# A change to a kernel

A Trainium2 kernel in Tile. Each change is traced through the code before it is run; then its result is given, and at the end why.

## The inputs

From the reference program:

~~~python
D_MODEL = 1024
BATCH = 1
SEQ = 1024
DEPTH = 1
HEAD_DIM = 64
NSA_HEADS = 8
NSA_KV = 2
NSA_GROUP = NSA_HEADS // NSA_KV
CMP_LEN = 32
CMP_STRIDE = 16
CMP_HIDDEN = 256
SEL_BLOCK = 64
SEL_TOPN = 8
SEL_Q_BLOCK = 64
NSA_WINDOW = 512
SWA_HEADS = 8
SWA_KV = 2
SWA_GROUP = SWA_HEADS // SWA_KV
SWA_WINDOW = 128
Q_BLOCK = 128
ROPE_THETA = 10000.0
LN_EPS = 1e-5
NEG_INF = -1e30
FORCE_SCORE = 1e9
NSA_WIDTH = NSA_HEADS * HEAD_DIM
SWA_WIDTH = SWA_HEADS * HEAD_DIM
NSA_KV_WIDTH = NSA_KV * HEAD_DIM
SWA_KV_WIDTH = SWA_KV * HEAD_DIM
DEEPNORM_ALPHA = (2 * DEPTH) ** 0.25
DEEPNORM_BETA = (8 * DEPTH) ** -0.25
IN_SPLITS = [NSA_WIDTH,
             2 * NSA_KV_WIDTH,
             2 * NSA_KV_WIDTH,
             2 * NSA_KV_WIDTH,
             3 * NSA_HEADS,
             NSA_WIDTH,
             SWA_WIDTH,
             2 * SWA_KV_WIDTH,
             SWA_WIDTH,
             2 * D_MODEL]
IN_WIDTH = sum(IN_SPLITS)
_drawn_inputs = setup_inputs
def setup_inputs(seed: int = 0) -> dict:
    key = jax.random.key(seed)
    ks = jax.random.split(key, 20)
    nrm = lambda k, shape, s: jax.random.normal(k, shape, jnp.float32) * s
    L = DEPTH
    x = jax.random.normal(ks[0], (BATCH, SEQ, D_MODEL), jnp.float32)
    c = jax.random.normal(ks[1], (BATCH, D_MODEL), jnp.float32)
    positions = (jnp.arange(SEQ, dtype=jnp.int32)[None, :]
                 + jax.random.randint(ks[2], (BATCH, 1), 0, 1024, dtype=jnp.int32))
    return {
        'x': x,
        'c': c,
        'positions': positions,
        'w_ada': nrm(ks[3], (L, D_MODEL, 3 * D_MODEL), 0.5 * D_MODEL ** -0.5),
        'b_ada': nrm(ks[4], (L, 3 * D_MODEL), 0.01),
        'w_in': nrm(ks[5], (L, D_MODEL, IN_WIDTH), D_MODEL ** -0.5),
        'cmp_pos_k': nrm(ks[6], (L, CMP_LEN, HEAD_DIM), 0.02),
        'cmp_w1_k': nrm(ks[7], (L, CMP_LEN * HEAD_DIM, CMP_HIDDEN), (CMP_LEN * HEAD_DIM) ** -0.5),
        'cmp_w2_k': nrm(ks[8], (L, CMP_HIDDEN, HEAD_DIM), CMP_HIDDEN ** -0.5),
        'cmp_pos_v': nrm(ks[9], (L, CMP_LEN, HEAD_DIM), 0.02),
        'cmp_w1_v': nrm(ks[10], (L, CMP_LEN * HEAD_DIM, CMP_HIDDEN), (CMP_LEN * HEAD_DIM) ** -0.5),
        'cmp_w2_v': nrm(ks[11], (L, CMP_HIDDEN, HEAD_DIM), CMP_HIDDEN ** -0.5),
        'sinks': nrm(ks[12], (L, SWA_HEADS), 0.5),
        'w_up_a': nrm(ks[13], (L, NSA_WIDTH, D_MODEL), DEEPNORM_BETA * NSA_WIDTH ** -0.5),
        'w_up_b': nrm(ks[14], (L, SWA_WIDTH, D_MODEL), DEEPNORM_BETA * SWA_WIDTH ** -0.5),
        'w_out': nrm(ks[15], (L, D_MODEL, D_MODEL), DEEPNORM_BETA * D_MODEL ** -0.5),
        'ln_g': 1.0 + nrm(ks[16], (L, D_MODEL), 0.01),
        'ln_b': nrm(ks[17], (L, D_MODEL), 0.01),
    }
def setup_inputs(seed=0):
    import zlib
    import numpy as np
    out = dict(_drawn_inputs(seed))
    spreads = {}
    factors = {'c': 3.258,
     'w_ada': 3.476,
     'b_ada': 8.0,
     'w_in': 3.229,
     'cmp_pos_k': 8.0,
     'cmp_w1_k': 8.0,
     'cmp_w2_k': 8.0,
     'cmp_pos_v': 49.325,
     'cmp_w1_v': 8.0,
     'cmp_w2_v': 8.0,
     'sinks': 200.0,
     'w_up_a': 4.79,
     'w_up_b': 4.254,
     'w_out': 3.147,
     'ln_g': 197.415,
     'ln_b': 192.958}
    for name, (base, spread) in spreads.items():
        noise = np.random.default_rng([zlib.crc32(name.encode()), seed]).standard_normal(out[name].shape)
        drawn = base * np.exp(spread * noise) if base else spread * noise
        out[name] = __import__('jax').numpy.asarray(drawn.astype(out[name].dtype))
    for name, factor in factors.items():
        out[name] = (out[name] * factor).astype(out[name].dtype)
    return out
~~~

## The kernel

This version passes the check below. Parts that the changes do not touch are left out, as marked.

~~~python
import math
from contextlib import ExitStack
import concourse.bass as bass
import concourse.tile as tile
from concourse import mybir
F32 = mybir.dt.float32
F32R = mybir.dt.float32r
BF = mybir.dt.bfloat16
F16 = mybir.dt.float16
I32 = mybir.dt.int32
AF = mybir.ActivationFunctionType
OP = mybir.AluOpType
AX = mybir.AxisListType
PSUM = bass.MemoryType.PSUM
DRAM = bass.MemoryType.DRAM
D = 1024
S = 1024
NT = 8
KT = 8
IN_W = 5144
OFF_QA, OFF_KVC, OFF_KVW, OFF_ZA, OFF_QB, OFF_KVB, OFF_ZB, OFF_GM = 0, 512, 1024, 1304, 1816, 2328, 2584, 3096
NEG = -1e30
LN_EPS = 1e-5
ALPHA = 2.0 ** 0.25
POFF = math.log(16.0)
TINY = 1.1754943508222875e-38
TWO_PI = 6.283185307179586
# ... lines 28 to 34 stand in the diff
class Layer:
    def __init__(self, ctx, tc, ins, out, dbg=None):
        self.tc, self.nc, self.I, self.out, self.dbg = tc, tc.nc, ins, out, dbg or {}
# ... lines 38 to 44 stand in the diff
    def pool(self, name, bufs=1, space=None, side=None):
        kw = dict(name=name, bufs=bufs, reuse_waits="tile")
        if space is not None:
            kw["space"] = space
        if side is not None:
            kw["side"] = side
        cm = self.tc.tile_pool(**kw)
        p = cm.__enter__()
        return p, cm
    def close(self, cm):
        cm.__exit__(None, None, None)
# ... lines 56 to 62 stand in the diff
                                base=0, channel_multiplier=-1)
        self.idr = c.tile([128, 128], F32R, name="idr")
        nc.vector.tensor_copy(self.idr, self.idf)
        self.mk = c.tile([128, 640], F32, name="mk")
        nc.gpsimd.memset(self.mk, 0.0)
        nc.gpsimd.affine_select(self.mk[:, 0:128], self.mk[:, 128:256], pattern=[[1, 128]], compare_op=OP.is_gt,
                                fill=NEG, base=0, channel_multiplier=-1)
        nc.gpsimd.affine_select(self.mk[:, 512:640], self.mk[:, 128:256], pattern=[[-1, 128]], compare_op=OP.is_ge,
                                fill=NEG, base=0, channel_multiplier=1)
        self.mkt = c.tile([128, 2, 128], F32, name="mkt")
        nc.gpsimd.affine_select(self.mkt[:, 0], self.mk[:, 128:256], pattern=[[1, 128]], compare_op=OP.is_ge,
                                fill=NEG, base=0, channel_multiplier=-1)
        nc.gpsimd.affine_select(self.mkt[:, 1], self.mk[:, 128:256], pattern=[[-1, 128]], compare_op=OP.is_gt,
                                fill=NEG, base=0, channel_multiplier=1)
# ... lines 77 to 85 left out
        for hf in range(2):
            p = slice(64 * hf, 64 * hf + 64)
            f = self.forced[p]
            nc.gpsimd.affine_select(f, f, pattern=[[-2, NT], [1, 16]], compare_op=OP.is_ge, fill=0.0, base=1 - hf,
                                    channel_multiplier=0)
            l = self.late[p]
            nc.gpsimd.affine_select(l, l, pattern=[[2, NT], [-1, 16]], compare_op=OP.is_ge, fill=NEG, base=hf,
# ... lines 93 to 100 stand in the diff
                                channel_multiplier=64)
        nc.gpsimd.affine_select(r80, ones, pattern=[[0, 1024]], compare_op=OP.is_equal, fill=0.0, base=-80,
                                channel_multiplier=1)
        nc.vector.tensor_tensor(self.es, b1, r80, op=OP.add)
        self.ew = c.tile([128, 128], F32R, name="ew")
        nc.gpsimd.affine_select(r80[:, :128], ones[:, :128], pattern=[[0, 128]], compare_op=OP.is_equal, fill=0.0,
                                base=-81, channel_multiplier=1)
        nc.vector.tensor_copy(self.ew, r80[:, :128])
    def tables(self):
        nc, c, su = self.nc, self.c, self.su
        pi = su.tile([8, 128], I32, name="pos_i")
        nc.sync.dma_start(pi, self.I["positions"].rearrange("a (t p) -> (a t) p", p=128))
        pf = su.tile([8, 128], F32, name="pos_f")
        nc.vector.tensor_copy(pf, pi)
        ps = self.ps.tile([128, 512], F32, name="b", tag="b")
        nc.tensor.transpose(ps[:, :8], pf, self.idf[:8, :8])
        pos = su.tile([128, 8], F32, name="pos")
        nc.vector.tensor_copy(pos, ps[:, :8])
# ... lines 119 to 125 stand in the diff
        n = scr[:, 1]
        magic = 12582912.0
        nc.vector.tensor_scalar(n, ang, 1.0 / TWO_PI, magic, op0=OP.mult, op1=OP.add)
        nc.vector.tensor_scalar(n, n, magic, None, op0=OP.subtract)
        r = scr[:, 2].rearrange("p a b -> p (a b)")
        nf, af = n.rearrange("p a b -> p (a b)"), ang.rearrange("p a b -> p (a b)")
        nc.vector.scalar_tensor_tensor(r, nf, -C1_2PI, af, op0=OP.mult, op1=OP.add)
        nc.vector.scalar_tensor_tensor(r, nf, -C2_2PI, r, op0=OP.mult, op1=OP.add)
        nc.vector.scalar_tensor_tensor(r, nf, -C3_2PI, r, op0=OP.mult, op1=OP.add)
        lim = 3.1415925
        nc.vector.tensor_scalar(r, r, lim, -lim, op0=OP.min, op1=OP.max)
        ab = scr[:, 3].rearrange("p a b -> p (a b)")
        nc.vector.scalar_tensor_tensor(ab, r, -1.0, r, op0=OP.mult, op1=OP.max)
        self.cos = c.tile([128, 8, 32], F32, name="cos")
        self.sin = c.tile([128, 8, 32], F32, name="sin")
        self.nsin = c.tile([128, 8, 32], F32, name="nsin")
        hp = su.tile([128, 1], F32, name="half_pi")
        nc.gpsimd.memset(hp, math.pi / 2)
        nc.scalar.activation(self.sin.rearrange("p a b -> p (a b)"), r, AF.Sin)
        nc.scalar.activation(self.cos.rearrange("p a b -> p (a b)"), ab, AF.Sin, bias=hp, scale=-1.0)
        nc.vector.tensor_scalar(self.nsin, self.sin, -1.0, None, op0=OP.mult)
        self.dump("cos", self.cos)
        self.dump("sin", self.sin)
    def w_in_src(self, col, n):
        w = self.I["w_in"].rearrange("l d c -> (l d) c")
        return lambda k: w[k * 128:(k + 1) * 128, col:col + n]
    def load_w(self, src, k, n, rawp, wp, eng):
        nc = self.nc
        raw = rawp.tile([128, n], F32, name="raw", tag="raw")
        nc.sync.dma_start(raw, src(k))
        if n <= 256:
            hl = wp.tile([128, 2, n], F32R, name="whl", tag="w")
            h, l = hl[:, 0, :], hl[:, 1, :]
        else:
            h = wp.tile([128, n], F32R, name="wh", tag="w")
            l = wp.tile([128, n], F32R, name="wl", tag="w")
        nc.scalar.copy(h, raw)
        eng.tensor_tensor(l, raw, h.bitcast(F32), op=OP.subtract)
        return h, l
    def proj(self, ps, t, w, ks=range(KT), first=0, last=KT - 1):
        tok = slice(t * 128, t * 128 + 128)
        for k in ks:
            h, l = w[k]
            self.mm(ps, self.uH[:, k, tok], h, k == first, False)
            self.mm(ps, self.uH[:, k, tok], l, False, False)
            self.mm(ps, self.uL[:, k, tok], h, False, k == last)
# ... lines 172 to 193 left out
    def k_evac(self, ps, kt, t0, n=2):
        nc = self.nc
        pb = ps.bitcast(F32).rearrange("p g i t -> p g (i t)")
        cols = slice(t0 * 128, (t0 + n) * 128)
        w = n * 128
# ... lines 199 to 212 stand in the diff
        crow = su.tile([8, 128], F32, name="crow")
        nc.sync.dma_start(crow, I["c"].rearrange("a (k p) -> (a k) p", p=128))
        brow = su.tile([16, 128], F32, name="brow")
# ... lines 216 to 225 stand in the diff
        nc.scalar.activation(csg, crow, AF.Sigmoid)
        nc.vector.tensor_tensor(csg, csg, crow, op=OP.mult)
        nc.tensor.transpose(ps[:, 0:8], csg, self.idf[:8, :8])
        nc.tensor.transpose(ps[:, 8:24], brow, self.idf[:16, :16])
        self.ccol = c.tile([128, 8], F32, name="ccol")
# ... lines 231 to 282 stand in the diff
        for i in range(2):
            nc.vector.bn_stats(st[:, i, :], x[:, i * 512:(i + 1) * 512])
        mv = p.tile([128, 2], F32, name="lnmv", tag="lnmv", bufs=3)
        nc.vector.bn_aggr(mv, st)
        rs = p.tile([128, 4], F32, name="lnrs", tag="lnrs", bufs=3)
        a, r, ve, o = (rs[:, i:i + 1] for i in range(4))
        nc.scalar.activation(a, mv[:, 1:2], AF.Sqrt, bias=self.eps)
        nc.vector.tensor_scalar(ve, mv[:, 1:2], LN_EPS, None, op0=OP.add)
        nc.vector.reciprocal(r, a)
        nc.vector.scalar_tensor_tensor(a, r, ve, r, op0=OP.mult, op1=OP.mult)
        nc.vector.tensor_scalar(a, a, -0.5, 1.5, op0=OP.mult, op1=OP.add)
        nc.vector.tensor_tensor(o, r, a, op=OP.mult)
        return mv, o
# ... lines 296 to 316 stand in the diff
            for g in range(2):
                for r in range(2):
                    nc.scalar.copy(self.kv2[r * 64:r * 64 + 64, :, g, (t - 1) * 64:(t + 1) * 64],
                                   src[g * 64:g * 64 + 64, :, :, r])
# ... lines 321 to 348 stand in the diff
                nc.gpsimd.tensor_copy(dst.rearrange("p (a b) -> p a b", a=8),
                                      self.ew.bitcast(F32)[64:128, None, :].to_broadcast([64, 8, 128]))
            else:
                nc.gpsimd.tensor_copy(dst, self.es.bitcast(F32)[64:128, :])
    def compress(self, cp, hp):
        nc, I = self.nc, self.I
        for v, nm in enumerate("kv"):
            prow = cp.tile([16, 128], F32, name="prow", tag="prow")
            nc.sync.dma_start(prow, I["cmp_pos_" + nm].rearrange("l (i r) d -> (l i) (r d)", r=2))
# ... lines 358 to 361 left out
            w2 = cp.tile([128, 2, 128], F32, name="w2", tag="w2")
# ... lines 363 to 367 left out
            for g in range(2):
                src = rawap(self.kv2, (v * 2 + g) * 512, [[1, 16], [8, 63]])
# ... lines 370 to 424 left out
        for _ in b:
            pass
class Att:
    def __init__(self, L, side, qo, work, psp):
        self.L, self.side, self.qo, self.w, self.p = L, side, qo, work, psp
# ... lines 430 to 432 left out
        self.qbt = []
# ... lines 434 to 441 left out
    def C(self, u):
        L, nc, w, p = self.L, self.nc, self.w, self.p
        g, qt = u
        st = self.U[u] = {}
        q = self.qo[:, qt, g * 256:(g + 1) * 256].rearrange("p (h d) -> p h d", h=4)
        qat = w.tile([128, 4, 2, 64], F32R, name="qat", tag="qat")
        qbt = st["qbt"] = self.qbt[self.n % 2]
        self.n += 1
# ... lines 450 to 456 stand in the diff
            nc.tensor.transpose(tr[:, h, :], qat[:, h].rearrange("p a d -> p (a d)"), L.idr)
        qa = st["qa"] = w.tile([128, 512], F32R, name="qa", tag="qa", bufs=3)
        nc.scalar.copy(qa, tr.bitcast(F32).rearrange("p h t -> p (h t)"))
        yield 0.25
        if self.side != "a":
            return
        sc = p.tile([128, 4, 64], F32, name="ms", tag="ms")
        for h in range(4):
            self.L.mm(sc[:, h, :], qa.bitcast(F32)[:, h * 128:h * 128 + 128], L.kcd[:, g, :], True, True)
# ... lines 466 to 499 left out
        tp = p.tile([128, 2, 128], F32, name="ms", tag="ms")
# ... lines 501 to 505 left out
        oc = p.tile([128, 4, 64], F32, name="ms", tag="ms")
# ... lines 507 to 519 left out
        L, nc, w, p = self.L, self.nc, self.w, self.p
        g, qt = u
        st = self.U[u]
        qa, qbt = st["qa"], st["qbt"]
# ... lines 524 to 526 left out
        for bi, (br, kts) in enumerate(brs):
# ... lines 528 to 560 left out
        m = w.tile([128, 4, 2], F32, name="mm", tag="mm", bufs=2)
        nc.vector.tensor_reduce(m, mx, axis=AX.X, op=OP.max)
# ... lines 563 to 570 left out
        tr = p.tile([128, 4, 128], F32R, name="ms", tag="ms")
# ... lines 572 to 576 left out
    def score(self, u, br, kt):
        L, nc, w, p = self.L, self.nc, self.w, self.p
        g, qt = u
        st = self.U[u]
        ps = p.tile([128, 512], F32, name="st", tag="st")
        cols = slice(kt * 128, kt * 128 + 128)
# ... lines 583 to 593 left out
        pl = w.tile([128, 512], F16, name="pl", tag="pl", bufs=3)
# ... lines 595 to 597 left out
        eng.tensor_tensor(pl, e, ph, op=OP.subtract)
        return ph, pl
    def weigh(self, u, br, kt, first, last, av, ph, pl):
        L = self.L
        g = u[0]
        v = L.V[br][:, kt, g, :]
        for h in range(4):
            b, i = divmod(h, 2)
# ... lines 606 to 612 stand in the diff
        a = w.tile([128, 4, VW], F32, name="avs", tag="avs")
        nc.scalar.copy(a.rearrange("p (b i) c -> p b (i c)", b=2), av[:, :, :2 * VW])
# ... lines 615 to 629 stand in the diff
            nc.gpsimd.tensor_tensor(q, q, s, op=OP.add)
        else:
# ... lines 632 to 644 stand in the diff
            for dt in gen:
                feed(dt)
        steps = []
        for u in units:
            for bi, (br, kts) in enumerate(self.branches(u)):
                for kt in kts:
                    steps.append((u, bi, br, kt, kt == kts[0], kt == kts[-1]))
# ... lines 652 to 656 left out
        cs, ms = {}, {}
# ... lines 658 to 682 left out
        av = None
# ... lines 684 to 687 left out
        emitted = {}
        for i in range(len(steps)):
            u, bi, br, kt, fst, lst = steps[i]
# ... lines 691 to 693 left out
            while si <= min(i + look, len(steps) - 1):
                su = steps[si][0]
                finish(ms, self.M, su)
                emitted[si] = self.score(su, steps[si][2], steps[si][3])
                si += 1
                feed(0.43)
            if ui + 1 < len(units):
                part(ms, self.M, units[ui + 1], k, n)
            if ui + 2 < len(units):
# ... lines 703 to 709 stand in the diff
            if k == n:
                if ui + 1 < len(units):
                    finish(ms, self.M, units[ui + 1])
                if ui + 2 < len(units):
                    finish(cs, self.C, units[ui + 2])
                self.U.pop(u)
        if fill is not None:
            for _ in fill:
                pass
def run_layer(L):
    tc, nc, I = L.tc, L.nc, L.I
    w_in = I["w_in"].rearrange("l d c -> (l d) c")
    L.c, c_cm = L.pool("const")
    pu, pu_cm = L.pool("u")
    L.uH = pu.tile([128, KT, S], F32R, name="uH")
    L.uL = pu.tile([128, KT, S], F32R, name="uL")
    L.gts = L.c.tile([128, NT, 24], F32, name="gts")
    L.sink = L.c.tile([128, 8], F32, name="sink")
# ... lines 728 to 785 stand in the diff
        src = L.w_in_src(col + g * 256, 256)
        w = [L.load_w(src, k, 256, rawp, wp, nc.gpsimd if k % 2 else nc.vector) for k in range(KT)]
        yield 0
        for t in range(NT):
            a = psp.tile([128, 512], F32, name="pj", tag="pj")
            for k in range(KT):
                L.proj(a[:, :256], t, w, ks=[k])
                yield 0.33
            raw = tp.tile([128, 4, 64], F32, name="qraw", tag="kraw")
            nc.scalar.copy(raw.rearrange("p h d -> p (h d)"), a[:, :256])
            L.rope(dst[:, t, g * 256:(g + 1) * 256].rearrange("p (h d) -> p h d", h=4), raw, 4, t, tp, nc.vector)
    def gm_block(b, wp, rawp, tp, psp):
        src = w_in[:, OFF_GM + b * 128:OFF_GM + b * 128 + 128].rearrange("(k p) c -> p k c", p=128)
        w = []
        for hf in range(2):
            raw = rawp.tile([128, 4, 128], F32, name="raw", tag="raw")
# ... lines 802 to 824 left out
        wk, wk_cm = L.pool("work", 1)
        ps, ps_cm = L.pool(psn, 1, space=PSUM)
        class PP:
            B = dict(st=2, ms=3, av=1, pj=1)
            def tile(self, shape, dt, name=None, tag=None):
                return ps.tile(shape, dt, name=name, tag=tag, bufs=self.B[tag])
        return wk, wk_cm, PP(), ps_cm
    def w_pools():
        wp, a = L.pool("w2", 10, side="right")
        rp, b = L.pool("w2raw", 3, side="right")
        return wp, rp, (b, a)
    wp, rp, w_cms = w_pools()
    wk, wk_cm, psp, ps_cm = side_pools("ps2")
    for _ in q_chunk(OFF_QA, 0, L.oa, wp, rp, wk, psp):
# ... lines 839 to 841 left out
    fill = chain(q1, *[gm_block(b, wp, rp, wk, psp) for b in range(10)])
    def before(u):
        if u[0] == 1:
            for _ in q1:
                pass
    A.run([(g, t) for g in range(2) for t in range(NT)], fill, before)
    L.dump("oa", L.oa)
    for cm in (ps_cm, wk_cm) + w_cms + (pk_cm,):
        L.close(cm)
    ob, ob_cm = L.pool("ob", side="right")
# ... lines 852 to 858 stand in the diff
    class TR3:
        def tile(self, shape, dt, name=None, tag=None):
            return psp.tile(shape, dt, name=name, tag="ms")
    for t in range(NT):
# ... lines 863 to 872 stand in the diff
    q1 = q_chunk(OFF_QB, 1, L.ob, wp, rp, wk, psp)
    fill = chain(q1, *[gm_block(b, wp, rp, wk, psp) for b in range(10, 16)])
    B.run([(g, t) for g in range(2) for t in range(NT)], fill, before, ratio=1.5)
    L.dump("ob", L.ob)
    for cm in (ps_cm, wk_cm, pk_cm) + w_cms:
        L.close(cm)
    py, py_cm = L.pool("y")
    yH = py.tile([128, 8, S], F32R, name="yH")
    yL = py.tile([128, 8, S], F32R, name="yL")
    wp, rp, w_cms = w_pools()
    wk, wk_cm = L.pool("work2", 2, side="right")
    ps, ps_cm = L.pool("ps4", 4, space=PSUM)
    def z_chunk(o, col, c, f0):
        src = L.w_in_src(col + c * 256, 256)
# ... lines 887 to 896 left out
    def y_trans(o, c, f0):
        for f in range(2):
            for th in range(2):
                tp = ps.tile([128, 512], F32, name="yt", tag="yt")
# ... lines 901 to 903 left out
                cols = slice(th * 512, th * 512 + 512)
# ... lines 905 to 911 left out
    for _ in prev:
        pass
    L.dump("y", yH.bitcast(F32))
    L.dump("ya", L.oa)
    for cm in (ps_cm, wk_cm) + w_cms + (ob_cm, oa_cm):
        L.close(cm)
    pg, pg_cm = L.pool("gateb", side="right")
    gateb = pg.tile([128, D], F32, name="gateb")
    wp, wp_cm = L.pool("w5", 10, side="right")
# ... lines 921 to 936 stand in the diff
        for i, nm in enumerate("ab"):
            raw = rp.tile([128, 4, 128], F32, name="raw", tag="raw")
            nc.sync.dma_start(raw, I["w_up_" + nm].rearrange("l (k p) c -> (l p) k c", p=128)[:, :, j * 128:j * 128 + 128])
            h = wp.tile([128, 4, 128], F32R, name="wh", tag="w")
            l = wp.tile([128, 4, 128], F32R, name="wl", tag="w")
            nc.scalar.copy(h, raw)
            nc.gpsimd.tensor_tensor(l, raw, h.bitcast(F32), op=OP.subtract)
            ws.append((h, l))
# ... lines 945 to 948 left out
        for th in range(2):
            tok = slice(th * 512, th * 512 + 512)
            for i in range(2):
                a = ps.tile([128, 512], F32, name="up", tag=f"up{i}")
                h, l = ws[i]
                for k in range(4):
                    y = i * 4 + k
                    L.mm(a, h[:, k, :], yH[:, y, tok], k == 0, False)
                    L.mm(a, l[:, k, :], yH[:, y, tok], False, False)
                    L.mm(a, h[:, k, :], yL[:, y, tok], False, k == 3)
                nc.vector.tensor_tensor(sg[i][:, tok], a, sg[i][:, tok], op=OP.mult)
            m = wk.tile([128, 512], F32, name="mg", tag="mg")
# ... lines 961 to 974 stand in the diff
    wp, wp_cm = L.pool("w6", 20, side="right")
    rp, rp_cm = L.pool("w6raw", 4, side="right")
    fo, fo_cm = L.pool("final")
    ps, ps_cm = L.pool("ps6", 4, space=PSUM)
    x = I["x"].rearrange("a (t p) d -> (a t) p d", p=128)
    o = L.out.rearrange("a (t p) d -> (a t) p d", p=128)
    z = fo.tile([128, NT, D], F32, name="z")
    lg = fo.tile([128, D], F32, name="lg")
    lb = fo.tile([128, D], F32, name="lb")
    wo = I["w_out"].rearrange("l d c -> (l d) c")
    for n in range(2):
        cols = slice(n * 512, n * 512 + 512)
# ... lines 987 to 993 left out
        for t in range(NT):
# ... lines 995 to 999 left out
            if n == 1:
                mv, rstd = L.ln_stats(z[:, t, :], fo)
                r = fo.tile([128, D], F32, name="res", tag="res", bufs=2)
                nc.vector.tensor_scalar(r, z[:, t, :], mv[:, 0:1], rstd, op0=OP.subtract, op1=OP.mult)
                nc.vector.tensor_tensor(r, r, lg, op=OP.mult)
                nc.gpsimd.tensor_tensor(r, r, lb, op=OP.add)
                nc.sync.dma_start(o[t], r)
    for cm in (ps_cm, fo_cm, rp_cm, wp_cm, pg_cm, pu_cm, c_cm):
        L.close(cm)
def layer_kernel(tc, *aps, dbg=None):
# ... lines 1010 to 1016 stand in the diff
        'cmp_pos_v', 'cmp_w1_v', 'cmp_w2_v', 'sinks', 'w_up_a', 'w_up_b', 'w_out', 'ln_g', 'ln_b']
_OUTS = [((1, 1024, 1024), 'float32')]
def kernel(**inputs):
    import numpy as _np
    import concourse.bacc as _bacc
    import concourse.tile as _tile
# ... lines 1023 to 1026 left out
    for name in _INS:
        a = _np.ascontiguousarray(inputs[name])
        arrays[f"in_{name}_dram"] = a
        args.append(nc.dram_tensor(f"in_{name}_dram", a.shape, _mybir.dt.from_np(a.dtype), kind="ExternalInput").ap())
# ... lines 1031 to 1037 stand in the diff
    return got[0]
~~~

## The check

Each version is built for the chip and then run in the instruction-level simulator with its race detector on. The run must end, and the outputs must be finite and agree with the reference within bounds. A version can fail by a data race, a semaphore race, a deadlock, NaN or inf, wrong values, a read of memory that it has not written, or a refusal by the build. The simulator fills memory that was never written with NaN and refuses most reads of bytes that still belong to an earlier tile. Tile gives a tile its slot at its first write; tiles of one tag take their slots in the order in which the code first writes them, while other ready work may be reordered; a deadlock over slots is found when the kernel is built.

## Change 1, to the kernel above

~~~diff
--- before.py
+++ after.py
@@ -28,7 +28,7 @@
 C1_2PI = 6.28125
 C2_2PI = 0.0019340515136718750
 C3_2PI = TWO_PI - C1_2PI - C2_2PI
-VW = 193
+VW = 129
 INV_FREQ = [10000.0 ** (-j / 32.0) for j in range(32)]
 def rawap(t, off, dims):
     return bass.AP(tensor=t.tensor, offset=t.offset + off, ap=[list(t.ap[0])] + [list(d) for d in dims])
@@ -38,7 +38,7 @@
         self.ctx = ctx
         self.flip = 0
     def mm(self, out, l, r, start, stop):
-        self.nc.tensor.matmul(out, l, r, start=start, stop=stop, skip_group_check=True)
+        return self.nc.tensor.matmul(out, l, r, start=start, stop=stop, skip_group_check=True)
     def dump(self, name, ap):
         if name in self.dbg:
             self.nc.sync.dma_start(self.dbg[name], ap)
@@ -56,7 +56,8 @@
     def consts(self):
         nc = self.nc
         c = self.c
-        ones = self.lnT[:, 0, :]
+        self.scr = self.su.tile([128, 2, 1024], F32, name="cscr", tag="wada", bufs=2)
+        ones = self.scr[:, 0, :]
         nc.gpsimd.memset(ones, 1.0)
         self.idf = c.tile([128, 128], F32, name="idf")
         nc.gpsimd.affine_select(self.idf, ones[:, :128], pattern=[[1, 128]], compare_op=OP.is_equal, fill=0.0,
@@ -93,8 +94,8 @@
                                     channel_multiplier=0)
         nc.gpsimd.memset(self.forced[:, :, 0:1], 1e9)
         self.es = c.tile([128, 1024], F32R, name="es")
-        b1 = self.lnT[:, 1, :]
-        r80 = self.lnT[:, 2, :]
+        b1 = self.scr[:, 1, :]
+        r80 = self.su.tile([128, 1024], F32, name="r80", tag="u", bufs=2)
         nc.gpsimd.affine_select(b1, ones, pattern=[[1, 1024]], compare_op=OP.is_ge, fill=0.0, base=64 * 64,
                                 channel_multiplier=-64)
         nc.gpsimd.affine_select(b1, b1, pattern=[[-1, 1024]], compare_op=OP.is_ge, fill=0.0, base=63 - 64 * 64,
@@ -119,7 +120,7 @@
         fr = su.tile([128, 32], F32, name="freq")
         for j in range(32):
             nc.gpsimd.memset(fr[:, j:j + 1], INV_FREQ[j])
-        scr = su.tile([128, 4, 8, 32], F32, name="scr", tag="ln", bufs=2)
+        scr = su.tile([128, 4, 8, 32], F32, name="scr", tag="u", bufs=2)
         ang = scr[:, 0]
         nc.vector.tensor_tensor(ang, pos[:, :, None].to_broadcast([128, 8, 32]),
                                 fr[:, None, :].to_broadcast([128, 8, 32]), op=OP.mult)
@@ -199,14 +200,28 @@
         nc.vector.tensor_copy(kt[0:64, :, 0, cols], pb[0:64, :, :w])
         nc.vector.tensor_copy(kt[64:128, :, 0, cols], pb[0:64, :, :w])
         nc.vector.tensor_copy(kt[0:64, :, 1, cols], pb[64:128, :, :w])
-    def v_triple(self, vt, t, vraw, tp):
-        nc = self.nc
-        v = vt[:, t]
-        nc.scalar.copy(v[:, :, 0:64], vraw)
-        r = tp.tile([128, 2, 64], F32, name="vres", tag="vres")
-        nc.gpsimd.tensor_tensor(r, vraw, v[:, :, 0:64], op=OP.subtract)
-        nc.scalar.copy(v[:, :, 64:128], r)
-        nc.gpsimd.tensor_tensor(v[:, :, 129:193], r, v[:, :, 64:128], op=OP.subtract)
+    def v_keep(self, br, t, src):
+        nc = self.nc
+        nc.scalar.copy(self.vr[br][:, t], src)
+        nc.vector.tensor_reduce(self.vm[br][:, t:t + 1], self.vr[br][:, t].rearrange("p g d -> p (g d)"), axis=AX.X,
+                                op=OP.max, apply_absolute_value=True)
+    def v_split(self, br, ps, tp):
+        nc = self.nc
+        m = tp.tile([128, 4], F32, name="vmx" + br)
+        nc.vector.tensor_reduce(m[:, 0:1], self.vm[br], axis=AX.X, op=OP.max)
+        nc.tensor.transpose(ps[:, :128], m[:, 0:1].to_broadcast([128, 128]), self.idf)
+        nc.vector.tensor_reduce(m[:, 1:2], ps[:, :128], axis=AX.X, op=OP.max)
+        nc.vector.tensor_scalar(m[:, 1:2], m[:, 1:2], 1e-30, None, op0=OP.max)
+        mi = m.bitcast(I32)
+        nc.vector.tensor_scalar(mi[:, 2:3], mi[:, 1:2], 0x7F800000, None, op0=OP.bitwise_and)
+        nc.vector.reciprocal(m[:, 3:4], m[:, 2:3])
+        nc.vector.tensor_scalar(m[:, 3:4], m[:, 3:4], 2.0 ** 14, None, op0=OP.mult)
+        inv = self.vinv[br]
+        nc.vector.tensor_scalar(inv, m[:, 2:3], 2.0 ** -14, None, op0=OP.mult)
+        v = self.V[br].rearrange("p t g c -> p (t g) c")
+        r = self.vr[br].rearrange("p t g d -> p (t g) d")
+        nc.scalar.activation(v[:, :, 0:64], r, AF.Copy, scale=m[:, 3:4])
+        nc.vector.scalar_tensor_tensor(v[:, :, 65:129], r, m[:, 3:4], v[:, :, 0:64], op0=OP.mult, op1=OP.subtract)
     def start(self):
         nc, I = self.nc, self.I
         su, c = self.su, self.c
@@ -216,10 +231,10 @@
         nc.sync.dma_start(brow, I["b_ada"].rearrange("a (k p) -> (a k) p", p=128)[0:16])
         x = I["x"].rearrange("a (t p) d -> (a t) p d", p=128)
         xt = []
-        for t in range(4):
-            xt.append(su.tile([128, D], F32, name="xt", tag="xt", bufs=4))
+        for t in range(NT):
+            xt.append(su.tile([128, D], F32, name="x", tag="x", bufs=6))
             nc.sync.dma_start(xt[t], x[t])
-        lnT = self.lnT = su.tile([128, KT, S], F32, name="lnT")
+        lnT = su.tile([128, KT, S], F32, name="lnT")
         self.consts()
         ps = self.ps.tile([128, 512], F32, name="b", tag="b")
         csg = su.tile([8, 128], F32, name="csg")
@@ -231,52 +246,70 @@
         bcol = su.tile([128, 16], F32, name="bcol")
         nc.vector.tensor_copy(self.ccol, ps[:, 0:8])
         nc.vector.tensor_copy(bcol, ps[:, 8:24])
-        self.tables()
+        self.onec = c.tile([128, 1], F32, name="onec")
+        nc.gpsimd.memset(self.onec, 1.0)
         self.eps = c.tile([128, 1], F32, name="eps")
         nc.gpsimd.memset(self.eps, LN_EPS)
         for t in range(NT):
-            if t >= 4:
-                xt.append(su.tile([128, D], F32, name="xt", tag="xt", bufs=4))
-                nc.sync.dma_start(xt[t], x[t])
-            ln = su.tile([128, D], F32, name="ln", tag="ln", bufs=2)
             mv, rstd = self.ln_stats(xt[t], su)
-            nc.vector.tensor_scalar(ln, xt[t], mv[:, 0:1], rstd, op0=OP.subtract, op1=OP.mult)
+            nc.vector.tensor_scalar(xt[t], xt[t], mv[:, 0:1], rstd, op0=OP.subtract, op1=OP.mult)
             for hf in range(2):
                 tr = self.ps.tile([128, 4, 128], F32, name="b", tag="b")
                 for k in range(4):
-                    nc.tensor.transpose(tr[:, k, :], ln[:, (hf * 4 + k) * 128:(hf * 4 + k + 1) * 128], self.idf)
-                dst = lnT[:, hf * 4:hf * 4 + 4, t * 128:(t + 1) * 128]
-                if hf:
-                    nc.scalar.copy(dst, tr)
-                else:
-                    nc.vector.tensor_copy(dst, tr)
+                    nc.tensor.transpose(tr[:, k, :], xt[t][:, (hf * 4 + k) * 128:(hf * 4 + k + 1) * 128], self.idf)
+                nc.scalar.copy(lnT[:, hf * 4:hf * 4 + 4, t * 128:(t + 1) * 128], tr)
         wa = I["w_ada"].rearrange("l (k p) c -> (l p) k c", p=128)
         src = self.w_in_src(OFF_KVC, 512)
-        acc = [self.ps.tile([128, 512], F32, name="b", tag="b") for _ in range(6)]
+        na = 7
+        acc = [self.ps.tile([128, 512], F32, name="b", tag="b") for _ in range(na)]
         w = {}
         for j in range(KT):
             wt = su.tile([128, KT, 2, 128], F32, name="wada", tag="wada", bufs=2)
             for i in range(2):
                 nc.sync.dma_start(wt[:, :, i, :], wa[:, :, i * D + j * 128:i * D + (j + 1) * 128])
+            w[j] = self.load_w(src, j, 512, self.rawp, self.wp, nc.gpsimd)
+            ac = su.tile([128, 2, 128], F32, name="modacc", tag="modacc", bufs=2)
+            af = ac.rearrange("p i c -> p (i c)")
+            for k in range(KT):
+                wk = wt[:, k].rearrange("p i c -> p (i c)")
+                if k == 0:
+                    nc.vector.tensor_scalar(af, wk, self.ccol[:, 0:1], None, op0=OP.mult)
+                else:
+                    nc.vector.scalar_tensor_tensor(af, wk, self.ccol[:, k:k + 1], af, op0=OP.mult, op1=OP.add)
             md = self.ps.tile([128, 2], F32, name="md", tag="b")
             for i in range(2):
-                for k in range(KT):
-                    self.mm(md[:, i:i + 1], wt[:, k, i, :], self.ccol[:, k:k + 1], k == 0, k == KT - 1)
+                self.mm(md[:, i:i + 1], ac[:, i, :], self.onec, True, True)
             mc = su.tile([128, 3], F32, name="mc", tag="mc", bufs=2)
             nc.vector.tensor_tensor(mc[:, 0:2], md, rawap(bcol, j, [[8, 2]]), op=OP.add)
             nc.vector.tensor_scalar(mc[:, 2:3], mc[:, 1:2], 1.0, None, op0=OP.add)
             nc.scalar.activation(self.uH[:, j, :], lnT[:, j, :], AF.Identity, bias=mc[:, 0:1], scale=mc[:, 2:3])
-            u = su.tile([128, S], F32, name="u", tag="ln", bufs=2)
+            u = su.tile([128, S], F32, name="u", tag="u", bufs=2)
             nc.vector.tensor_scalar(u, lnT[:, j, :], mc[:, 2:3], mc[:, 0:1], op0=OP.mult, op1=OP.add)
-            nc.gpsimd.tensor_tensor(self.uL[:, j, 0:512], u[:, 0:512], self.uH.bitcast(F32)[:, j, 0:512], op=OP.subtract)
-            nc.vector.tensor_tensor(self.uL[:, j, 512:], u[:, 512:], self.uH.bitcast(F32)[:, j, 512:], op=OP.subtract)
-            w[j] = self.load_w(src, j, 512, self.rawp, self.wp, nc.vector)
-            for t in range(6):
+            nc.gpsimd.tensor_tensor(self.uL[:, j, :], u, self.uH.bitcast(F32)[:, j, :], op=OP.subtract)
+            for t in range(na):
                 self.proj(acc[t], t, w, ks=[j])
-        if "u" in self.dbg:
-            for j in range(KT):
-                self.dump("u", self.uH.bitcast(F32)) if j == 0 else None
         self.w1, self.acc1 = w, acc
+    def gate_row(self, grow):
+        nc, I, su = self.nc, self.I, self.su
+        wa = I["w_ada"].rearrange("l (k p) c -> (l p) k c", p=128)
+        row = su.tile([1, D], F32, name="grow", tag="u", bufs=2)
+        nc.sync.dma_start(row, I["b_ada"][:, 2 * D:3 * D])
+        ga = su.tile([128, D], F32, name="gacc", tag="u", bufs=2)
+        for k2 in range(4):
+            wt = su.tile([128, 2, D], F32, name="wga", tag="wada", bufs=2)
+            nc.sync.dma_start(wt, wa[:, k2 * 2:k2 * 2 + 2, 2 * D:3 * D])
+            for i in range(2):
+                k = k2 * 2 + i
+                if k == 0:
+                    nc.vector.tensor_scalar(ga, wt[:, 0, :], self.ccol[:, 0:1], None, op0=OP.mult)
+                else:
+                    nc.vector.scalar_tensor_tensor(ga, wt[:, i, :], self.ccol[:, k:k + 1], ga, op0=OP.mult, op1=OP.add)
+        for i in range(2):
+            ps = self.ps.tile([128, 512], F32, name="b", tag="b")
+            self.mm(ps, self.onec.to_broadcast([128, 128]), ga[:, i * 512:i * 512 + 512], True, True)
+            cols = slice(i * 512, i * 512 + 512)
+            nc.vector.tensor_tensor(row[:, cols], ps[0:1, :], row[:, cols], op=OP.add)
+        nc.sync.dma_start(grow, row)
     def ln_stats(self, x, p):
         nc = self.nc
         st = p.tile([128, 2, 6], F32, name="lnst", tag="lnst", bufs=3)
@@ -296,21 +329,21 @@
     def evac_c1(self, t, ps, tp, trp):
         nc = self.nc
         kraw = tp.tile([128, 4, 64], F32, name="kraw", tag="kraw")
-        vraw = tp.tile([128, 2, 2, 64], F32, name="vraw", tag="vraw")
+        vraw = tp.tile([128, 2, 64], F32, name="vraw", tag="vraw")
         p4 = ps.rearrange("p (s b d) -> p s b d", s=2, b=2)
         nc.scalar.copy(kraw.rearrange("p (s h) d -> p s (h d)", s=2), p4[:, :, 0, :])
-        nc.scalar.copy(vraw.rearrange("p s h d -> p s (h d)"), p4[:, :, 1, :])
+        nc.scalar.copy(vraw.rearrange("p h d -> p (h d)"), p4[:, 0, 1, :])
+        self.v_keep("s", t, p4[:, 1, 1, :].rearrange("p (h d) -> p h d", h=2))
         kr = tp.tile([128, 4, 64], F32, name="kr", tag="kr")
         self.rope(kr, kraw, 4, t, tp, nc.vector)
         hl = self.split_k(kr[:, 2:4, :], tp)
-        self.v_triple(self.V["s"], t, vraw[:, 1], tp)
         i = t % 2
         if i == 0:
             self.trk = trp.tile([128, 2, 2, 128], F32R, name="trk", tag="trk")
             self.trc = trp.tile([128, 2, 2, 128], F32, name="trc", tag="trc")
         self.k_transposes(self.trk, hl, i)
         nc.tensor.transpose(self.trc[:, 0, i, :], kr[:, 0:2, :].rearrange("p h d -> p (h d)"), self.idf)
-        nc.tensor.transpose(self.trc[:, 1, i, :], vraw[:, 0].rearrange("p h d -> p (h d)"), self.idf)
+        nc.tensor.transpose(self.trc[:, 1, i, :], vraw.rearrange("p h d -> p (h d)"), self.idf)
         if i == 1:
             self.k_evac(self.trk, self.K["s"], t - 1)
             src = self.trc.rearrange("p v i (m r) -> p v (i m) r", r=2)
@@ -321,28 +354,29 @@
     def evac_c2(self, t, ps, tp, trp):
         nc = self.nc
         kraw = tp.tile([128, 2, 64], F32, name="kraw2", tag="kraw")
-        vraw = tp.tile([128, 2, 64], F32, name="vraw2", tag="vraw")
         nc.scalar.copy(kraw.rearrange("p h d -> p (h d)"), ps[:, 0:128])
-        nc.scalar.copy(vraw.rearrange("p h d -> p (h d)"), ps[:, 128:256])
+        self.v_keep("w", t, ps[:, 128:256].rearrange("p (h d) -> p h d", h=2))
         nc.scalar.activation(self.gts[:, t, :], ps[:, 256:280], AF.Sigmoid)
-        self.kv_tail(t, kraw, vraw, "w", tp, trp)
-    def kv_tail(self, t, kraw, vraw, br, tp, trp):
+        self.kv_tail(t, kraw, "w", tp, trp)
+    def kv_tail(self, t, kraw, br, tp, trp):
         nc = self.nc
         kr = tp.tile([128, 2, 64], F32, name="kr2", tag="kr")
         self.rope(kr, kraw, 2, t, tp, nc.vector)
         hl = self.split_k(kr, tp)
-        self.v_triple(self.V[br], t, vraw, tp)
         i = t % 2
         if i == 0:
             self.trk = trp.tile([128, 2, 2, 128], F32R, name="trk", tag="trk")
         self.k_transposes(self.trk, hl, i)
         if i == 1:
             self.k_evac(self.trk, self.K[br], t - 1)
-    def new_kv(self, p, br, e):
-        nc = self.nc
+    def new_kv(self, p, br, vp):
+        nc = self.nc
+        self.vr[br] = vp.tile([128, NT, 2, 64], F32, name="vr" + br, bufs=1)
+        self.vm[br] = vp.tile([128, NT], F32, name="vm" + br, bufs=1)
         self.K[br] = p.tile([128, 2, 2, 1024], F32R, name="K" + br)
-        self.V[br] = p.tile([128, NT, 2, VW], BF, name="V" + br)
-        nc.gpsimd.memset(self.V[br][:, :, :, 128:129], 1.0)
+        self.V[br] = p.tile([128, NT, 2, VW], F16, name="V" + br)
+        self.vinv[br] = p.tile([128, 1], F32, name="vinv" + br)
+        nc.gpsimd.memset(self.V[br][:, :, :, 64:65], 1.0)
         for g in range(2):
             dst = self.K[br][64:128, g, 1, :]
             if br == "w":
@@ -450,7 +484,7 @@
         nc.scalar.activation(qat[:, :, 0, :], q, AF.Copy, scale=0.125)
         nc.vector.scalar_tensor_tensor(qat[:, :, 1, :], q, 0.125, qat.bitcast(F32)[:, :, 0, :], op0=OP.mult,
                                        op1=OP.subtract)
-        nc.gpsimd.tensor_copy(qbt[:, :, 0:64], qat.bitcast(F32)[:, :, 0, :])
+        nc.scalar.activation(qbt[:, :, 0:64], q, AF.Copy, scale=0.125)
         yield 0
         tr = p.tile([128, 4, 128], F32R, name="ms", tag="ms")
         for h in range(4):
@@ -606,7 +640,8 @@
             o = av[:, b, i * VW:(i + 1) * VW]
             hs = slice(h * 128, h * 128 + 128)
             L.mm(o, ph[:, hs], v, first and i == 0, False)
-            L.mm(o[:, :129], pl[:, hs], v[:, :129], False, last and i == 1)
+            r = L.mm(o, pl[:, hs], v, False, last and i == 1)
+        return r
     def combine(self, u, bi, av):
         L, nc, w = self.L, self.nc, self.w
         g, qt = u
@@ -615,15 +650,16 @@
         cf = w.tile([128, 2, 4], F32, name="cf", tag="cf", bufs=2)
         q = self.qo[:, qt, g * 256:(g + 1) * 256].rearrange("p (h d) -> p h d", h=4)
         s = w.tile([128, 4, 64], F32, name="osum", tag="osum")
-        nc.gpsimd.tensor_tensor(s, a[:, :, 0:64], a[:, :, 64:128], op=OP.add)
-        den = a[:, :, 128]
+        nc.gpsimd.tensor_tensor(s, a[:, :, 0:64], a[:, :, 65:129], op=OP.add)
+        den = a[:, :, 64]
         if self.side == "b":
             nc.vector.tensor_tensor(cf[:, 0], den, self.U[u]["es"][:, 1], op=OP.add)
             den = cf[:, 0]
         nc.vector.reciprocal(cf[:, 1], den)
         if self.side == "a":
             nc.vector.tensor_tensor(cf[:, 1], cf[:, 1], self.gate(u, bi + 1), op=OP.mult)
-        nc.gpsimd.tensor_tensor(s, s, a[:, :, 129:193], op=OP.add)
+        else:
+            nc.vector.tensor_scalar(cf[:, 1], cf[:, 1], L.vinv["b"], None, op0=OP.mult)
         cb = cf[:, 1, :, None].to_broadcast([128, 4, 64])
         if self.side == "a":
             nc.vector.tensor_tensor(s, s, cb, op=OP.mult)
@@ -632,13 +668,19 @@
             nc.vector.tensor_tensor(q, s, cb, op=OP.mult)
     def run(self, units, fill, before=None, ahead=2, ratio=0.6):
         filled = spent = 0.0
+        self.anchor = None
+        anchors = []
         alive = [fill is not None]
         def feed(dt):
             nonlocal filled, spent
             spent += dt
             while alive[0] and filled < spent * ratio:
                 try:
-                    filled += next(fill) or 0.01
+                    if self.anchor is not None:
+                        with self.L.tc.issue_after(self.anchor):
+                            filled += next(fill) or 0.01
+                    else:
+                        filled += next(fill) or 0.01
                 except StopIteration:
                     alive[0] = False
         def drain(gen):
@@ -703,7 +745,8 @@
                 part(cs, self.C, units[ui + 2], k, n)
             if fst:
                 av = self.p.tile([128, 2, 512], F32, name="av", tag="av")
-            self.weigh(u, br, kt, fst, lst, av, *emitted.pop(i))
+            anchors.append(self.weigh(u, br, kt, fst, lst, av, *emitted.pop(i)).ins)
+            self.anchor = anchors[max(0, len(anchors) - 3)]
             feed(0.54)
             if lst:
                 self.combine(u, bi, av)
@@ -728,58 +771,67 @@
     L.kcd = L.c.tile([128, 2, 64], F32, name="kcd")
     L.vcb = L.c.tile([128, 2, 128], F32, name="vcb")
     L.spill = tc.dram_tile([16, 128, S], F32, name="gm_raw")
-    L.wp, wp_cm = L.pool("w", 17, side="right")
+    L.wp, wp_cm = L.pool("w", 16, side="right")
     L.rawp, rawp_cm = L.pool("wraw", 3, side="right")
     L.su, su_cm = L.pool("start")
     L.ps, ps_cm = L.pool("ps0", 8, space=PSUM)
     L.start()
+    L.tables()
+    L.grow = tc.dram_tile([1, D], F32, name="gate_row")
+    L.gate_row(L.grow)
     nc.sync.dma_start(L.sink, bass.AP(tensor=I["sinks"].tensor, offset=I["sinks"].offset, ap=[[0, 128], [1, 8]]))
     w, acc = L.w1, L.acc1
-    for t in (6, 7):
+    L.close(su_cm)
+    pk, pk_cm = L.pool("kv")
+    L.K, L.V, L.vr, L.vm, L.vinv = {}, {}, {}, {}, {}
+    w2p, w2p_cm = L.pool("wb", 16)
+    r2p, r2p_cm = L.pool("wbraw", 3)
+    pe, pe_cm = L.pool("evac", 2)
+    L.new_kv(pk, "s", pe)
+    L.new_kv(pk, "w", pe)
+    src = L.w_in_src(OFF_KVW, 280)
+    w2 = [L.load_w(src, k, 280, r2p, w2p, nc.gpsimd if k % 2 else nc.vector) for k in range(KT)]
+    for t in range(len(acc), NT):
         acc.append(L.ps.tile([128, 512], F32, name="b", tag="b"))
         L.proj(acc[t], t, w)
-    L.close(su_cm)
-    pk, pk_cm = L.pool("kv")
-    L.K, L.V = {}, {}
-    L.new_kv(pk, "s", None)
-    L.new_kv(pk, "w", None)
-    pe, pe_cm = L.pool("evac", 2)
+    L.close(rawp_cm)
+    L.close(wp_cm)
     cp, cp_cm = L.pool("cmp", 1, side="right")
     L.kv2 = cp.tile([128, 2, 2, 512], F32, name="kv2")
-    trp = L.ps
     class TR:
         def tile(self, shape, dt, name=None, tag=None):
             return L.ps.tile(shape, dt, name=name, tag="b")
     tr = TR()
     for t in range(NT):
         L.evac_c1(t, acc[t], pe, tr)
+    L.v_split("s", L.ps.tile([128, 512], F32, name="vtr", tag="b"), pe)
     L.close(ps_cm)
     ps, ps_cm = L.pool("ps1", 1, space=PSUM)
     class TR2:
         def tile(self, shape, dt, name=None, tag=None):
-            return ps.tile(shape, dt, name=name, tag="tr", bufs=2)
+            return ps.tile(shape, dt, name=name, tag="tr", bufs=3)
     tr2 = TR2()
     def c2():
-        src = L.w_in_src(OFF_KVW, 280)
-        w = [L.load_w(src, k, 280, L.rawp, L.wp, nc.gpsimd if k % 2 else nc.vector) for k in range(KT)]
         for t in range(NT):
             a = ps.tile([128, 512], F32, name="pj", tag="pj", bufs=3)
-            L.proj(a[:, :280], t, w)
+            L.proj(a[:, :280], t, w2)
             yield 2.9
             L.evac_c2(t, a, pe, tr2)
     class HP:
         def tile(self, shape, dt, name=None, tag=None):
             return ps.tile(shape, dt, name=name, tag=tag, bufs=1)
     mix(c2(), L.compress(cp, HP()), 0.75)
+    L.v_split("w", tr2.tile([128, 512], F32, name="vtr"), pe)
+    for i, br in ((1, "s"), (2, "w")):
+        gv = rawap(L.gts, i, [[3, NT * 8]])
+        nc.vector.tensor_scalar(gv, gv, L.vinv[br], None, op0=OP.mult)
     for n, a in (("kcd", L.kcd), ("vcb", L.vcb), ("gts", L.gts), ("kv2", L.kv2)):
         L.dump(n, a)
     L.dump("Ks", L.K["s"].bitcast(F32))
     L.dump("Kw", L.K["w"].bitcast(F32))
     L.close(ps_cm)
-    L.close(cp_cm)
-    L.close(pe_cm)
-    L.close(rawp_cm)
-    L.close(wp_cm)
+    for cm in (cp_cm, pe_cm, r2p_cm, w2p_cm):
+        L.close(cm)
     oa, oa_cm = L.pool("oa", side="right")
     L.oa = oa.tile([128, NT, 512], F32, name="oa")
     def q_chunk(col, g, dst, wp, rawp, tp, psp):
@@ -852,7 +904,7 @@
     L.ob = ob.tile([128, NT, 512], F32, name="ob")
     wp, rp, w_cms = w_pools()
     pk, pk_cm = L.pool("kvb")
-    L.new_kv(pk, "b", None)
+    L.new_kv(pk, "b", pk)
     wk, wk_cm, psp, ps_cm = side_pools("ps3")
     src = L.w_in_src(OFF_KVB, 256)
     w = [L.load_w(src, k, 256, rp, wp, nc.gpsimd if k % 2 else nc.vector) for k in range(KT)]
@@ -863,10 +915,10 @@
         a = psp.tile([128, 512], F32, name="pj", tag="st")
         L.proj(a[:, :256], t, w)
         kraw = wk.tile([128, 2, 64], F32, name="kraw2", tag="kraw")
-        vraw = wk.tile([128, 2, 64], F32, name="vraw2", tag="vraw")
         nc.scalar.copy(kraw.rearrange("p h d -> p (h d)"), a[:, 0:128])
-        nc.scalar.copy(vraw.rearrange("p h d -> p (h d)"), a[:, 128:256])
-        L.kv_tail(t, kraw, vraw, "b", wk, TR3())
+        L.v_keep("b", t, a[:, 128:256].rearrange("p (h d) -> p h d", h=2))
+        L.kv_tail(t, kraw, "b", wk, TR3())
+    L.v_split("b", psp.tile([128, 512], F32, name="vtr", tag="ms"), wk)
     for _ in q_chunk(OFF_QB, 0, L.ob, wp, rp, wk, psp):
         pass
     B = Att(L, "b", L.ob, wk, psp)
@@ -921,16 +973,6 @@
     rp, rp_cm = L.pool("w5raw", 3, side="right")
     wk, wk_cm = L.pool("work3", 2, side="right")
     ps, ps_cm = L.pool("ps5", 2, space=PSUM)
-    gacc = wk.tile([128, D], F32, name="gacc", bufs=1)
-    wa = I["w_ada"].rearrange("l d c -> (l d) c")
-    nc.sync.dma_start(gateb, bass.AP(tensor=I["b_ada"].tensor, offset=I["b_ada"].offset + 2 * D, ap=[[0, 128], [1, D]]))
-    def gate_step(k):
-        raw = wk.tile([128, D], F32, name="wga", tag="wga")
-        nc.sync.dma_start(raw, wa[k * 128:(k + 1) * 128, 2 * D:3 * D])
-        if k == 0:
-            nc.vector.tensor_scalar(gacc, raw, L.ccol[:, 0:1], None, op0=OP.mult)
-        else:
-            nc.vector.scalar_tensor_tensor(gacc, raw, L.ccol[:, k:k + 1], gacc, op0=OP.mult, op1=OP.add)
     for j in range(KT):
         ws = []
         sg = []
@@ -961,14 +1003,9 @@
             nc.gpsimd.tensor_tensor(m, sg[0][:, tok], sg[1][:, tok], op=OP.add)
             nc.scalar.copy(L.uH[:, j, tok], m)
             nc.vector.tensor_tensor(L.uL[:, j, tok], m, L.uH.bitcast(F32)[:, j, tok], op=OP.subtract)
-        gate_step(j)
     L.dump("mT", L.uH.bitcast(F32))
-    ones = wk.tile([128, 128], F32, name="onesf", bufs=1)
-    nc.gpsimd.memset(ones, 1.0)
-    for i in range(2):
-        a = ps.tile([128, 512], F32, name="up", tag="up0")
-        L.mm(a, ones, gacc[:, i * 512:i * 512 + 512], True, True)
-        nc.vector.tensor_tensor(gateb[:, i * 512:i * 512 + 512], a, gateb[:, i * 512:i * 512 + 512], op=OP.add)
+    nc.sync.dma_start(gateb, L.grow[0:1, :].partition_broadcast(128) if False else bass.AP(
+        tensor=L.grow.tensor, offset=L.grow.offset, ap=[[0, 128], [1, D]]))
     L.dump("gate", gateb)
     for cm in (ps_cm, wk_cm, rp_cm, wp_cm, py_cm):
         L.close(cm)
@@ -1010,7 +1047,6 @@
     names = _INS
     ins = dict(zip(names, aps[:len(names)]))
     with ExitStack() as ctx:
-        ctx.enter_context(tc.manual_schedule())
         L = Layer(ctx, tc, ins, aps[len(names)], dbg)
         run_layer(L)
 _INS = ['x', 'c', 'positions', 'w_ada', 'b_ada', 'w_in', 'cmp_pos_k', 'cmp_w1_k', 'cmp_w2_k',
@@ -1031,7 +1067,7 @@
     for i, (shape, dtype) in enumerate(_OUTS):
         dt = _mybir.dt.from_np(_np.dtype(dtype))
         args.append(nc.dram_tensor(f"out_{i}_dram", shape, dt, kind="ExternalOutput").ap())
-    with _tile.TileContext(nc) as tc:
+    with _tile.TileContext(nc, schedule_with_timeline_sim=True) as tc:
         layer_kernel(tc, *args)
     r = _run(nc, [arrays], core_ids=[0])
     got = tuple(r.results[0][f"out_{i}_dram"] for i in range(len(_OUTS)))
~~~

### Trace

1. Hunks in order.
- VW goes 193→129; `mm` returns its instruction.
- Constant scratch moves from lnT to `cscr` (tag wada) and `r80` (tag u); `scr` of `tables` moves to tag u.
- `v_triple` becomes `v_keep`/`v_split`.
- `start`: x tag of 6 slots, in-place normalisation, 7 accumulators, modulation on VectorE with a matmul against `onec`, `tables` later, `gate_row` added.
- `evac_c1`/`evac_c2`/`kv_tail`/`new_kv`: V is F16, with `vr`, `vm`, `vinv`.
- `qbt` is written by ScalarE; `weigh`, `combine` and the `issue_after` fill change.
- `run_layer`: w pool 17→16, new wb/wbraw pools, tr 2→3 slots, gates scaled, gate row through DRAM.
- Automatic scheduling replaces manual.

2. Constants. `ones` = scr[:,0], written by memset; b1 = scr[:,1] and r80 are written by `affine_select` before `es` reads them. `wt` 0 takes wada's second slot, and `wt` 1 waits for cscr, whose readers need no `wt`. Tag u: r80, u0, u1 (after r80), …, u7, then `scr`, `row`, `ga`. `row` and `ga` live together in two slots and nothing later uses the tag. No ring forms. Lines 77 to 85 are left out, so any use of lnT there cannot be checked.

3. x tag. Loads 0 to 5 fill six slots; load 6 is written in code before xt[0] is read. Can xt[0] release without something queued behind load 6? Its readers are `ln_stats`, the in-place `tensor_scalar` and eight transposes, needing idf, eps and PSUM. The earlier csg/brow transposes need `crow` and `brow`, loaded before x. The positions load now comes later and is not needed here. So load 6 obtains its slot, and load 7 follows xt[1].

4. PSUM tag b, 8 slots. In j=0, md0 is written first, then acc0..acc6: exactly eight. md1 reuses md0 after `mc` has read it, and so on to md7. Then come the `tables` transpose, two `gate_row` tiles and acc[7], one slot in turn. Now all eight are acc. `evac_c1(0)` reads acc[0] into kraw, vraw and vr; its slot goes to trk. trc needs acc[1], whose three ScalarE reads go into second kraw/vraw slots and vr[:,1]; none waits for trc. `v_keep` reduces from vr, not PSUM. At t=2, trk takes acc[2]'s slot. This drains.

5. Modulation. ac[p,i,c] = Σk ccol[p,k]·w[k·128+p, iD+j·128+c]; ac.T @ onec sums partitions, giving [128,1] per i. Two `True, True` matmuls share md's bank: the second clears bits, not data, as the Trainium skill's PSUM page states, so column 0 survives. Values match the old sums.

6. Start space, added in bytes. u 65536; w 16×2048 = 32768; wraw 6144. start: x 24576, lnT 32768, wada 16384, u 8192, modacc 2048 = 83968, and small tiles about 3264. Const, visible plus forced and late at 512 each: about 15744. The total is 207424 against about 208 KiB. About 5 KiB remain for tiles created in unseen lines; nothing printed exceeds it. Afterwards u, const, w, wraw, kv (K 32768, V 2×4128), wb 17920 and wbraw 3360 come to about 182.8 kB; evac adds vr 8192 and kraw/vraw/kr 5120 plus unseen rope temporaries, inside the limit as far as visible.

7. Pool stacks. Left: const, u, start closed, then kv, wb, wbraw, evac; right: w, wraw closed inner first, then cmp. The final order cp, pe, r2p, w2p is inside-out. w needs 8×2 = 16 tiles, and wb likewise: exact fits with no seventeenth request.

8. ps1 banks: tr 3 + pj 3 = 6, leaving 2 for the one-slot tags of compress. Those lines are left out; a third tag would be refused. This stays an open doubt.

9. `v_split` numbers. Per-token maxima reduce to m[:,0]; the transpose of its broadcast puts m[j] in every row, and the max over columns is global. The mask keeps the exponent, 2^e. The skill's DVE state page says a bit-mode immediate is a raw pattern; the builder's encoding of the integer is not visible. Then v·2^14/2^e is below 2^15, under the F16 maximum; low parts are at most 8. High plus low keep about 22 bits. inv = 2^e·2^-14 undoes the scale exactly. The 1e-30 floor avoids zero. Only columns already written of `m` are read.

10. V layout. High 0:64, ones at 64 by memset, low 65:129: all 129 columns written. `o` for i=1 covers 129:258, inside 512. `den = a[:, :, 64]` sums ph+pl; the numerator adds 0:64 and 65:129. Side b multiplies by vinv; side a folds it into gts columns 1 and 2. Does gate column 1 belong to "s"? `gate(u, bi + 1)` follows branch order, and `branches` and `gate` are left out; with a (head, 3) layout and s first, it agrees. All eight sigmoid writes precede the scaling in code. The compressed gate, column 0, is unscaled, and its V never went through vinv.

11. Automatic order and has_written. In `weigh`, head i=1 starts without `start`, so it must follow i=0's clear in its bank. Could the scheduler swap them, the columns being disjoint? Dependencies are by bank within a tensor, and two TensorE instructions in one bank keep queue order, so the clear stays first.

12. `issue_after`. Anchors are returned matmuls, three steps back, always traced before the fill. Edges point backward, so no cycle is added in trace order; fill tiles keep their first-write order. StopIteration leaves the `with` and reaches the same `except`.

13. Gate row. `row` = b_ada plus ps[0:1], stored to the DRAM tile by DMA; much later gateb reads offset 0 with [[0,128],[1,D]]. Is the load ordered? The skill's DMA page says the same queue does not order them, so a semaphore is needed. The AP is built on `L.grow.tensor`, in the way `rawap` names SBUF tiles, so the access carries the same tensor and the wait can be generated. The `partition_broadcast` branch is not evaluated.

14. `qbt` now rounds 0.125·q directly, in the product's own dtype; its declaration is left out. ScalarE may write that SBUF. Side-b space: vr 4096+vm balances V −2048, avs −1024, vraw/vres −1024, nearly level.

15. Weighing. No printed line yields a certain fault. The riskiest new access is the DRAM gate read, closed by `tensor=L.grow.tensor`; next come the ps1 bank count and start space, resting on unseen lines. The forecast is a pass, with build refusal as the main alternative.

Verdict before the run: it passes the check (chance of passing: 71 in 100).

### Result

The version passed the check.

## Why change 1 passed

A near version was refused by the build:

~~~text
ValueError: Not enough space for pool "work3" with 32.5 kb per partition, max_allocated=0 in MemoryType.SB. There was 32.46875 kb per partition left
  Pool allocated at kernel.py:52
  line 1063, in kernel: layer_kernel(tc, *args)
  line 1043, in layer_kernel: run_layer(L)
  line 1037, in run_layer: L.close(cm)
  line 55, in close: cm.__exit__(None, None, None)
~~~

From that version to this one (the hunks that bear on the fault; 3 others are left out):

~~~diff
--- before.py
+++ after.py
@@ -290,4 +290,25 @@
                 self.proj(acc[t], t, w, ks=[j])
         self.w1, self.acc1 = w, acc
+    def gate_row(self, grow):
+        nc, I, su = self.nc, self.I, self.su
+        wa = I["w_ada"].rearrange("l (k p) c -> (l p) k c", p=128)
+        row = su.tile([1, D], F32, name="grow", tag="u", bufs=2)
+        nc.sync.dma_start(row, I["b_ada"][:, 2 * D:3 * D])
+        ga = su.tile([128, D], F32, name="gacc", tag="u", bufs=2)
+        for k2 in range(4):
+            wt = su.tile([128, 2, D], F32, name="wga", tag="wada", bufs=2)
+            nc.sync.dma_start(wt, wa[:, k2 * 2:k2 * 2 + 2, 2 * D:3 * D])
+            for i in range(2):
+                k = k2 * 2 + i
+                if k == 0:
+                    nc.vector.tensor_scalar(ga, wt[:, 0, :], self.ccol[:, 0:1], None, op0=OP.mult)
+                else:
+                    nc.vector.scalar_tensor_tensor(ga, wt[:, i, :], self.ccol[:, k:k + 1], ga, op0=OP.mult, op1=OP.add)
+        for i in range(2):
+            ps = self.ps.tile([128, 512], F32, name="b", tag="b")
+            self.mm(ps, self.onec.to_broadcast([128, 128]), ga[:, i * 512:i * 512 + 512], True, True)
+            cols = slice(i * 512, i * 512 + 512)
+            nc.vector.tensor_tensor(row[:, cols], ps[0:1, :], row[:, cols], op=OP.add)
+        nc.sync.dma_start(grow, row)
     def ln_stats(self, x, p):
         nc = self.nc
@@ -757,4 +778,6 @@
     L.start()
     L.tables()
+    L.grow = tc.dram_tile([1, D], F32, name="gate_row")
+    L.gate_row(L.grow)
     nc.sync.dma_start(L.sink, bass.AP(tensor=I["sinks"].tensor, offset=I["sinks"].offset, ap=[[0, 128], [1, 8]]))
     w, acc = L.w1, L.acc1
@@ -951,14 +974,4 @@
     wk, wk_cm = L.pool("work3", 2, side="right")
     ps, ps_cm = L.pool("ps5", 2, space=PSUM)
-    gacc = wk.tile([128, D], F32, name="gacc", bufs=1)
-    wa = I["w_ada"].rearrange("l d c -> (l d) c")
-    nc.sync.dma_start(gateb, bass.AP(tensor=I["b_ada"].tensor, offset=I["b_ada"].offset + 2 * D, ap=[[0, 128], [1, D]]))
-    def gate_step(k):
-        raw = wk.tile([128, D], F32, name="wga", tag="wga")
-        nc.sync.dma_start(raw, wa[k * 128:(k + 1) * 128, 2 * D:3 * D])
-        if k == 0:
-            nc.vector.tensor_scalar(gacc, raw, L.ccol[:, 0:1], None, op0=OP.mult)
-        else:
-            nc.vector.scalar_tensor_tensor(gacc, raw, L.ccol[:, k:k + 1], gacc, op0=OP.mult, op1=OP.add)
     for j in range(KT):
         ws = []
@@ -991,12 +1004,7 @@
             nc.scalar.copy(L.uH[:, j, tok], m)
             nc.vector.tensor_tensor(L.uL[:, j, tok], m, L.uH.bitcast(F32)[:, j, tok], op=OP.subtract)
-        gate_step(j)
     L.dump("mT", L.uH.bitcast(F32))
-    ones = wk.tile([128, 128], F32, name="onesf", bufs=1)
-    nc.gpsimd.memset(ones, 1.0)
-    for i in range(2):
-        a = ps.tile([128, 512], F32, name="up", tag="up0")
-        L.mm(a, ones, gacc[:, i * 512:i * 512 + 512], True, True)
-        nc.vector.tensor_tensor(gateb[:, i * 512:i * 512 + 512], a, gateb[:, i * 512:i * 512 + 512], op=OP.add)
+    nc.sync.dma_start(gateb, L.grow[0:1, :].partition_broadcast(128) if False else bass.AP(
+        tensor=L.grow.tensor, offset=L.grow.offset, ap=[[0, 128], [1, D]]))
     L.dump("gate", gateb)
     for cm in (ps_cm, wk_cm, rp_cm, wp_cm, py_cm):
~~~

The place where the near version broke is the `work3` pool. It opens while const, `uH`/`uL`, `yH`/`yL`, `gateb`, `w5` and `w5raw` are held.

The near version still built the gate there: `gacc` 4096 bytes, `wga` 2 × 4096, `onesf` 512, together 12,800 bytes or 12.5 KiB. The message gives 32.5 KiB wanted and 32.46875 left, so it missed by 32 bytes. The rule comes from the message: a pool that exceeds the remaining bytes is refused.

A likely source of the 32 bytes is `onec`, a new const tile of 4 bytes, if tiles are padded to 32. No printed hunk adds or removes it, so it appears to stand in both versions. The kernel before the change held the same three gate tiles without `onec`, and fitted.

This version deletes those tiles. That leaves 20 KiB: `mg` 4 KiB, and by subtraction 16 KiB for the `sg` tiles, whose lines are left out. `gate_row`, called after `L.start()` and `L.tables()` while the `start` pool is still open, does the sum there, reusing tags `u` and `wada`, and parks one row in DRAM. Later `tensor=L.grow.tensor, offset=L.grow.offset, ap=[[0, 128], [1, D]]` fills `gateb`; naming that tensor lets the load be ordered after `nc.sync.dma_start(grow, row)`. The run reported no race there.

The trace in hindsight. The forecast was right. Step 13 closed the moved gate row on its real ordering line. But no step added up `work3`, where the near version broke; step 6 totals only the start and evac phases, so the relief from removing `gacc`, `wga` and `onesf` went unstated.

Step 6, "about 182.8 kB": the listed tiles with `vinv` give 182,560 bytes. Its start total of 207,424 recounts correctly.

Steps 2, 6, 8, 9, 10 and 14 left doubts on unseen lines or builder encoding. The pass settles for build and simulator that start fits, that the `ps1` tags fit, and that the mask immediate and gate order give right values. That the values are right is not settled for a chip.

To carry over. When a change adds even a tiny tile to a pool held for the whole kernel, add up every later phase in bytes, not only the phase being edited; when work moves to an earlier phase, check both the bytes freed and the DRAM hand-over.
